# A change to a kernel

A Trainium2 kernel in raw Bass. Each change is traced through the code before it is run; then its result is given, and at the end why.

## The inputs

From the reference program:

~~~python
D_MODEL = 1024
BATCH = 1
SEQ = 256
DEPTH = 2
N_MIXERS = 2
MLA_HEADS = 8
MLA_Q_RANK = 384
MLA_KV_RANK = 256
MLA_NOPE_DIM = 128
MLA_ROPE_DIM = 64
MLA_V_DIM = 128
ROPE_THETA = 10000.0
MOBA_HEADS = 8
MOBA_HEAD_DIM = D_MODEL // MOBA_HEADS
MOBA_BLOCK = 256
MOBA_TOP_K = 3
REL_BUCKETS = 32
REL_MAX_DISTANCE = 1024
D_FF = 4 * D_MODEL
Q_BLOCK = 128
RMS_EPS = 1e-6
N_MLA_LAYERS = (DEPTH + 1) // 2
N_MOBA_LAYERS = DEPTH // 2
DEPTH_2 = 1
GRID_W = 64
CTX_LEN = 256
EPS = 1e-6
NA_HEADS = 8
HEAD_DIM = 64
NA_WIDTH = NA_HEADS * HEAD_DIM
NA_ROWS = 8
NA_COLS = 16
SSD_HEADS = 8
SSD_HEAD_DIM = 64
SSD_WIDTH = SSD_HEADS * SSD_HEAD_DIM
SSD_GROUPS = 2
SSD_STATE = 128
SSD_CONV = 3
SSD_CHUNK = 128
GN = SSD_GROUPS * SSD_STATE
XBC_WIDTH = SSD_WIDTH + 2 * GN
MIX_WIDTH = NA_WIDTH + SSD_WIDTH
IN_WIDTH = 3 * NA_WIDTH + SSD_WIDTH + XBC_WIDTH + 2 * SSD_HEADS
D_FF_2 = 2816
FFN_CONV = 3
_drawn_inputs = setup_inputs
def setup_inputs(seed=0):
    out = dict(first_inputs(seed))
    for name, value in second_inputs(seed + 1).items():
        if name != "x":
            out[name + "_2"] = value
    return out
def setup_inputs(seed=0):
    import zlib
    import numpy as np
    out = dict(_drawn_inputs(seed))
    spreads = {}
    factors = {'mla_q_a_norm': 5.154,
     'mla_kv_a_norm': 3.461,
     'mla_q_nope_norm': 5.835,
     'mla_q_rope_norm': 8.0,
     'mla_k_nope_norm': 7.248,
     'mla_k_rope_norm': 8.0,
     'moba_q_norm': 8.0,
     'moba_k_norm': 8.0,
     'ctx_2': 5.284,
     'ada_b_2': 4.563,
     'norm1_w_2': 3.671,
     'rpb_2': 8.0,
     'ssd_conv_b_2': 57.518,
     'a_log_2': 3.469,
     'ssd_d_2': 64.0,
     'ssd_norm_w_2': 5.502,
     'norm2_w_2': 3.37,
     'ffn_conv_b_2': 35.345}
    for name, (base, spread) in spreads.items():
        noise = np.random.default_rng([zlib.crc32(name.encode()), seed]).standard_normal(out[name].shape)
        drawn = base * np.exp(spread * noise) if base else spread * noise
        out[name] = __import__('jax').numpy.asarray(drawn.astype(out[name].dtype))
    for name, factor in factors.items():
        out[name] = (out[name] * factor).astype(out[name].dtype)
    return out
~~~

## The kernel

This version passes the check below. Parts that the changes do not touch are left out, as marked.

~~~python
import math
from contextlib import ExitStack
import numpy as np
import concourse.bass as bass
from concourse import mybir
F32 = mybir.dt.float32
F32R = mybir.dt.float32r
I32 = mybir.dt.int32
ALU = mybir.AluOpType
ACT = mybir.ActivationFunctionType
AX = mybir.AxisListType
P = 128
# ... lines 13 to 16 left out
H = 8
QR, KVR, NOPE, ROPE, VD = 384, 256, 128, 64, 128
FF = 4096
BUCKETS = 32
# ... lines 21 to 29 left out
ROWS = dict(q_rope=ROPE, k_rope=ROPE, table=BUCKETS * H, dt_bias=16, a_log=16, ssd_d=8)
# ... lines 31 to 40 left out
GEMMS = [("mla_in", 4, 4, 2), ("mla_uq", 4, 8, 1), ("mla_ukv", 2, 8, 1), ("mla_o", 4, 4, 2), ("mlp0", 32, 16, 1),
         ("qkv", 12, 12, 2), ("moba_o", 4, 4, 2), ("mlp1", 32, 16, 1),
         ("dt", 1, 1, 1), ("xs", 2, 4, 1), ("bc", 2, 4, 1), ("q", 2, 2, 2), ("k", 2, 6, 1), ("z", 2, 2, 2),
         ("v", 2, 4, 2), ("out", 4, 4, 2), ("glu", 22, 22, 1)]
def alternate(steps):
    seq = [(0, 0), (0, 1), (1, 0)]
    for s in range(1, steps):
        seq += [(0, s + 1)] if s + 1 < steps else []
        seq.append((1, s))
    return seq
SMALL = [("h0", 4), ("cT", 3), ("kpe", 1), ("qn", 4), ("kn", 4), ("qp", 2), ("att0", 24), ("m0", 4), ("d0", 4),
         ("h1", 4), ("q1", 4), ("k1", 4), ("att1", 24), ("m1", 4), ("d1", 4), ("hx", 4),
         ("cum", 1), ("cumcol", 1), ("later", 1), ("xsrow", 5), ("state", 2), ("cb", 2),
         ("nq", 2), ("nk", 2), ("na", 32), ("seg", 8), ("yoff", 4), ("yT", 2), ("m2", 4), ("d2", 4)]
def plan():
# ... lines 56 to 61 left out
    for name, n, units, group in GEMMS:
        first_chunk[name], first_unit[name] = chunk, unit
        if name in MLPS:
            for is_down, step in alternate(n // 2):
                if not is_down:
                    released.append(("gemm", unit + step + 1))
                elif step < n // 2 - 1:
# ... lines 69 to 72 left out
        else:
            per = units * group // n
            for j in range(n):
# ... lines 76 to 78 left out
                else:
                    released.append(("gemm", unit + per * (j // group + 1)))
        chunk += n
        unit += units
        if name == "mlp1":
            first_unit["ada"], first_unit["hc"] = unit, unit + 5
            unit += 9
        if name == "v":
            first_unit["na_o"], first_unit["y"] = unit, unit + 4
            unit += 6
# ... lines 89 to 95 stand in the diff
HID0 = dict(mlp0=0, mlp1=16, glu=32)
def causal_order():
    seq = [("S", 0), ("S", 1), ("S", 2)]
    for h in range(H):
        seq.append(("P", h))
        if h + 3 < H:
            seq.append(("S", h + 3))
        seq.append(("O", h))
    return seq, {x: n for n, x in enumerate(seq)}
def window_order():
    seq = [("S", 0), ("S", 1), ("S", 2)]
    for i in range(2 * H):
        seq.append(("P", i))
        if i + 3 < 2 * H:
            seq.append(("S", i + 3))
        if i % 2 == 0 and i:
            seq.append(("O", i // 2 - 1))
    seq.append(("O", H - 1))
    units, n = {}, 0
    for kind, i in seq:
# ... lines 116 to 118 left out
    return seq, units
def spread(ap, at, n):
    dims = [list(x) for x in ap.ap]
    dims.insert(1 + at, [0, n])
    return bass.AP(ap.tensor, ap.offset, dims)
def program(nc, weights, x_in, ctx_in, cols_in, rows_in, consts_in, select_in, pos_col_in, pos_row_in, rpb_in, gates_dram,
            final_dram, out):
    with ExitStack() as stack:
# ... lines 127 to 141 left out
        stat = sbuf("stat", [P, 384])
# ... lines 143 to 170 left out
        q0 = view(arena, 0, 2, H * 192)
        kv = view(arena, 3072, 2, H * 256)
# ... lines 173 to 235 left out
        dve_step, act_step, pool_step = sem("dve_step"), sem("act_step"), sem("pool_step")
# ... lines 237 to 240 left out
        sq_ready, sq_used = sem("squares_ready"), sem("squares_used")
# ... lines 242 to 260 left out
        def gemm_gone(eng, u):
            eng.wait_ge(gemm_free[u % 4], u // 4 + 1)
# ... lines 263 to 266 left out
        class Steps:
            def __init__(self, eng, semaphore):
                self.eng, self.sem, self.n, self.turn = eng, semaphore, 0, 0
            def step(self, ins):
                ins.then_inc(self.sem, 1)
                self.n += 1
            def settle(self):
                self.eng.wait_ge(self.sem, self.n + self.turn)
            def enter(self, i, per, first=0):
                self.turn, self.per, self.before = per * i - per * first if first else per * i, per, self.n
            def leave(self, turns):
                assert self.n == self.before + self.per
                self.turn, self.n = 0, self.before + self.per * turns
        seq_c, unit_c = causal_order()
        seq_w, unit_w = window_order()
        def released(eng, c, i=None, per=0):
            kind, value = RELEASED[c]
            semaphore = {"gemm": gemm_ready, "down": down_used, "small": small_ready}[kind]
            eng.wait_ge(semaphore, value if i is None else per * i + value)
# ... lines 286 to 297 left out
        def _(sp):
# ... lines 299 to 309 left out
            def load_loop(name, a, pitch, turns):
                with sp.Fori(0, turns) as i:
                    for j in range(pitch):
                        load(name, a + j, i, pitch)
            def load_mlp(name, turns):
                for j in range(3):
                    load(name, j)
                load_loop(name, 3, 8, turns)
                for j in range(3 + 8 * turns, weights[name].shape[0]):
                    load(name, j)
            for name in ("mla_in", "mla_uq", "mla_ukv", "mla_o"):
                load_all(name)
            load_mlp("mlp0", 3)
            load_loop("qkv", 0, 4, 3)
            load_all("moba_o")
            sp.wait_ge(gemm_ready, GU["mlp1"])
            sp.dma_start(ctx, ctx_in).then_inc(ctx_in_sb, 16)
            load_mlp("mlp1", 3)
# ... lines 328 to 352 left out
            with sp.Fori(0, 4) as i:
# ... lines 354 to 365 left out
            sp.wait_ge(stored, 32)
        @block.gpsimd
        def _(pool):
            pool.memset(half[:, :], -0.5).then_inc(pool_step, 1)
            pool.wait_ge(pool_step, 1)
            def roots(first, last):
                for n in range(first, last):
# ... lines 373 to 403 stand in the diff
                if u >= 4:
                    pe.wait_ge(small_free[u % 4], u // 4)
            def gemm_start(u, i=None):
                if u >= 4:
                    pe.wait_ge(gemm_free[u % 4], u // 4 if i is None else i + u // 4)
            def weights_in(c, i=None, pitch=0):
                pe.wait_ge(lo_ready, c + 1 if i is None else pitch * i + (c + 1))
# ... lines 411 to 449 left out
            def rows_gemm(name, chunks, kts, width, piece, lhs, group=1):
                per = len(lhs) * (width // piece)
                for j in range(0, chunks, group):
                    rows_units(GC[name] + j, GU[name] + per * (j // group), kts, width, piece, lhs, group)
# ... lines 454 to 463 left out
            def mlp(name, steps, tiles, turns, after=None):
                c0, u0, d0 = GC[name], GU[name], SU[MLPS[name]]
                seq = alternate(steps)
# ... lines 467 to 469 left out
                def down(n, s, i=None):
# ... lines 471 to 473 left out
                    for half_ in range(2):
                        for t in range(2):
                            for k in range(tiles):
                                kt = (s % 2) * 2 + k
                                ins = product(sbank(d0 + 2 * half_ + t)[:, :], act_pair(1, kt, t * P, P),
# ... lines 479 to 485 left out
                for n in range(3):
                    if n == 2:
                        for u in range(d0, d0 + 4):
                            small_start(u)
                    (down if seq[n][0] else up)(n, seq[n][1])
                with pe.Fori(0, turns) as i:
                    for n in range(3, 11):
                        (down if seq[n][0] else up)(n, seq[n][1], i)
                for n in range(3 + 8 * turns, len(seq)):
                    (down if seq[n][0] else up)(n, seq[n][1])
                    if after:
                        after(n)
            def causal_attention(name, scores, value, count):
                for kind, h in seq_c:
# ... lines 500 to 503 left out
                    elif kind == "P":
# ... lines 505 to 517 left out
            rows_gemm("mla_in", 4, 4, 352, 352, rows_of(0), 2)
# ... lines 519 to 524 left out
            rows_gemm("mla_uq", 4, 3, 384, 384, rows_of(1))
            rows_gemm("mla_ukv", 2, 2, 1024, 512, rows_of(1, 3))
            pe.wait_ge(heads_normed, 1)
            flip(SU["kpe"], [(P * t, kpe2[:, t, :]) for t in range(2)])
            for n in range(4):
                flip(SU["qn"] + n, [(T * a + P * t, q0[:, t, (2 * n + a) * 192:(2 * n + a) * 192 + NOPE])
                                    for a in range(2) for t in range(2)])
            for n in range(4):
                flip(SU["kn"] + n, [(T * a + P * t, kv[:, t, (2 * n + a) * 256:(2 * n + a) * 256 + NOPE])
# ... lines 534 to 548 left out
            causal_attention("att0", scores0, lambda t, h: kv[:, t, h * 256 + NOPE:(h + 1) * 256], 0)
            for h in range(H):
                small_gone(pe, SU["att0"] + unit_c[("O", h)])
            rows_gemm("mla_o", 4, 4, 512, 512, rows_of(1), 2)
            rows_to_cols("m0", 1)
            pe.wait_ge(act_lo, LO["m0"])
            mlp("mlp0", 16, 2, 3)
            rows_to_cols("h1", 2)
            pe.wait_ge(act_lo, LO["h1"])
            with pe.Fori(0, 3) as i:
# ... lines 559 to 574 left out
            rows_gemm("moba_o", 4, 4, 512, 512, rows_of(1), 2)
# ... lines 576 to 600 left out
            mlp("mlp1", 16, 2, 3, ada_and_context)
# ... lines 602 to 687 left out
            for u in (GU["k"] + 2, GU["k"] + 5):
                gemm_gone(pe, u)
            for u in range(GU["v"], GU["v"] + 4):
                gemm_gone(pe, u)
            for kind, i in seq_w:
# ... lines 693 to 699 left out
                elif kind == "P":
# ... lines 701 to 758 left out
            for p in range(4):
                gemm_gone(pe, GU["na_o"] + p)
# ... lines 761 to 765 left out
            d0 = SU["d2"]
# ... lines 767 to 769 left out
            def down(s, i=None):
# ... lines 771 to 773 left out
                for half_ in range(2):
                    for t in range(2):
                        ins = product(sbank(d0 + 2 * half_ + t)[:, :], act_pair(1, at, t * P, P),
# ... lines 777 to 784 left out
            for u in range(d0, d0 + 4):
                small_start(u)
            down(0)
            with pe.Fori(0, 5) as i:
# ... lines 789 to 793 left out
        def _(act):
# ... lines 795 to 807 left out
            def used(c, i=None, pitch=0):
                per = {"gemm": 4, "down": pitch // 2}.get(RELEASED[c][0], 0)
                released(act, c, i, per)
                if c + 2 < CHUNKS:
                    split_hi(c + 2, i, pitch)
# ... lines 813 to 826 left out
            def cols_hi(name, which=0):
                for n in range(4):
                    if which:
                        gemm_gone(act, GU[name] + n)
                    else:
                        small_gone(act, SU[name] + n)
                    copy(tokens_of(which, 0, 4 * (n % 2), n // 2), quarters_of(n)).then_inc(act_hi, 1)
            def x_squares(units, ns, small=False, gated=None):
                for n in ns:
                    if gated is None:
                        (small_gone if small else gemm_gone)(act, units + n)
                    else:
                        act.wait_ge(x_added, gated + n + 1)
                    t, a = n % 2, 512 * (n // 2)
                    act.activation(xn[:, t, a:a + 512], x[:, t, a:a + 512], ACT.Square,
                                   accum_out=stat[:, 72 + n:73 + n]).then_inc(x_sq, 1)
            def norm_second_tile(root):
                act.wait_ge(roots_ready, root)
# ... lines 845 to 851 stand in the diff
                c0, seq = GC[name], alternate(steps)
                def chunk(n, i=None):
                    used(c0 + n, i, 8)
                    if not seq[n][0]:
                        hidden(seq[n][1], i)
                    if beside:
                        beside(n, i)
                for n in range(3):
                    chunk(n)
# ... lines 861 to 867 stand in the diff
            act.wait_ge(params_in, 80)
            act.activation(sc[:, :, :], col("c", 0, 16).rearrange("p (a b) -> p a b", a=2), ACT.Silu)\
                .then_inc(silu_c, 1)
            cols_hi("h0")
            act.wait_ge(angles, 1)
# ... lines 873 to 879 stand in the diff
                small_out(act, SU["cT"] + n)
                for f in range(fs):
                    k = 2 * n + f
# ... lines 883 to 893 stand in the diff
                        act.wait_ge(sq_used, n - 1)
                    w = 192 if each == 192 else NOPE
                    src = gbank(u)[:, 0:2 * each].rearrange("p (a b) -> p a b", a=2)[:, :, 0:w]
                    sq = att[:, 512 * (n % 2):512 * (n % 2) + 2 * w].rearrange("p (a b) -> p a b", a=2)
                    act.activation(sq, src, ACT.Square).then_inc(sq_ready, 1)
                    copy(dst[:, t, 2 * each * p:2 * each * (p + 1)], gbank(u)[:, 0:2 * each])\
                        .then_inc(gemm_free[u % 4], 1)
                    n += 1
            small_empty(SU["kpe"], kpT, T)
            for n in range(4):
                pair_empty(SU["qn"] + n, pair(qnT, n), col("q_nope"))
            for n in range(4):
# ... lines 906 to 911 stand in the diff
                    act.wait_ge(max_ready, count + h + 1)
                    for tile, a, n in ((1, 0, 256), (0, 256, 128)):
                        ins = act.activation(att[:, 1024 + 512 * b + a:1024 + 512 * b + a + n],
                                             att[:, 512 * b + a:512 * b + a + n], ACT.Exp,
                                             bias=stat[:, 56 + 2 * b + tile:57 + 2 * b + tile],
                                             accum_out=stat[:, 60 + 2 * b + tile:61 + 2 * b + tile])
                    ins.then_inc(exp_done, 1)
# ... lines 919 to 933 left out
            def all_used(name, n):
                for j in range(n):
                    used(GC[name] + j)
            def t5_terms_of(n, i=None):
                b = n - 1
                if b < 1:
                    return
                k = 0 if i is None else i
                act.wait_ge(t5_above, 8 * k + b)
                if b >= 2:
                    act.wait_ge(pool_step, 40 * k + (5 * (b - 2) + 1))
                for h in range(3, H):
                    ins = copy(t5_term(b, h), above(b), deltas[:, bass.ds(8 * H * k + (H * b + h), 1)])
                ins.then_inc(t5_terms, 1)
            def square_relu(name, beside=None):
                def hidden(s, i=None):
                    u = GU[name] + s
                    act.activation(relu_t[:, s % 2, :], gbank(u)[:, :], ACT.Relu).then_inc(gemm_free[u % 4], 1)
                    act.wait_ge(gemm_free[u % 4], u // 4 + 1 if i is None else i + (u // 4 + 1))
                    act.activation(acts[:, 1, 0, 512 * (s % 2):512 * (s % 2) + 512], relu_t[:, s % 2, :], ACT.Square)\
# ... lines 954 to 966 stand in the diff
                    used(c0 + j, i, 4)
                    for m in range(j - 1, j + 1) if j % 2 else ():
                        u = u0 + m
                        gemm_out(act, u, i)
                        act.wait_ge(sq_used, 4 * i + (15 + m))
                        act.activation(att[:, 512 * (m % 2):512 * (m % 2) + 512], gbank(u)[:, :], ACT.Square)\
                            .then_inc(sq_ready, 1)
                        copy(qkv[:, m % 2, bass.ds(i * 1024 + 512 * (m // 2), 512)], gbank(u)[:, :])\
                            .then_inc(gemm_free[u % 4], 1)
            for j in range(4):
                used(c0 + 8 + j)
                for m in range(j - 1, j + 1) if j % 2 else ():
                    empty(u0 + 8 + m, qkv[:, m % 2, 2048 + 512 * (m // 2):2560 + 512 * (m // 2)])
            for n in range(4):
                pair_empty(SU["q1"] + n, pair(q1T, n), col("moba_q"))
            for n in range(4):
# ... lines 983 to 995 stand in the diff
            act.activation(stat[:, 80:96], row("a_log"), ACT.Exp).then_inc(a_exp, 1)
            act.wait_ge(sp_u, 1)
            act.activation(tmp(4), tmp(3), ACT.Ln).then_inc(sp_ln, 1)
            conv_units = [(GU["xs"] + f, xsT[:, f, :], 512) for f in range(4)] \
                + [(GU["bc"] + g, BT[:, g, :], 512) for g in range(2)] \
                + [(GU["bc"] + 2 + g, CT[:, g, :], 256) for g in range(2)]
            for j in range(4):
                used(GC["xs"] + j)
# ... lines 1004 to 1008 left out
                for n in (2 * j, 2 * j + 1):
                    u, y, m = conv_units[n]
                    gemm_gone(act, u)
                    act.activation(y, y, ACT.Silu).then_inc(conv_act, 1)
            all_used("q", 2)
            for j in range(2):
                used(GC["k"] + j)
# ... lines 1016 to 1019 left out
            all_used("z", 2)
# ... lines 1021 to 1024 left out
            all_used("v", 2)
# ... lines 1026 to 1061 left out
                small_gone(act, SU["seg"] + h)
                act.activation(E[:, h % 2, :], E[:, h % 2, :], ACT.Exp).then_inc(seg_exp, 1)
            for n in range(2):
                u = SU["yT"] + n
                small_out(act, u)
                for a in range(2):
                    k = 4 + 2 * n + a
                    ins = copy(acts[:, 1, 0, k * T:(k + 1) * T], sbank(u)[:, T * a:T * (a + 1)],
# ... lines 1070 to 1077 stand in the diff
                bb = cols[:, bass.ds(4 * k + (CA["fconv_b"] + s), 1)]
                released(act, GC["glu"] + s, i, 4)
                act.activation(gact[:, b, :], gbank(u)[:, 0:T], ACT.Identity, scale=w, bias=bb).then_inc(glu_mid, 1)
                if s + 2 < KF2:
                    split_hi(GC["glu"] + s + 2, i, 4)
                act.wait_ge(glu_taps, 4 * k + (s + 1))
                act.activation(gact[:, b, :], gact[:, b, :], ACT.Silu).then_inc(glu_act, 1)
                act.wait_ge(gemm_free[u % 4], u // 4 + 1 + k)
# ... lines 1086 to 1091 left out
            with act.Fori(0, 4) as i:
# ... lines 1093 to 1096 left out
            x_squares(SU["d2"], range(4), gated=4)
        @block.vector
        def _(v):
            st = Steps(v, dve_step)
            step, settle = st.step, st.settle
            roots = []
            def inverse_rms(at, widths):
                a = at
                for n, width in widths:
                    ins = v.tensor_scalar(stat[:, a:a + n], stat[:, a:a + n], 1.0 / width, EPS, ALU.mult, ALU.add)
                    a += n
                    if (n, width) != widths[-1] or a - at != sum(w[0] for w in widths):
                        step(ins)
                ins.then_inc(means_ready, 1)
                roots.append((at, a))
                assert roots[-1] == ROOTS[len(roots) - 1]
                v.wait_ge(roots_ready, len(roots))
# ... lines 1114 to 1116 left out
            def norm_rows(src, dst, junk):
# ... lines 1118 to 1120 left out
                inverse_rms(0, [(2, D)])
                for t in range(2):
                    v.tensor_scalar(dst[:, t, :], src[:, t, :], stat[:, t:t + 1], None, ALU.mult).then_inc(normed, 1)
            def sum_squares_of_x(norm):
# ... lines 1125 to 1127 left out
                inverse_rms(0, [(2, D)])
# ... lines 1129 to 1136 left out
            def used(c, i=None, pitch=0):
                if c + 2 < CHUNKS:
                    split_lo(c + 2, i, pitch)
            def all_used(name, n):
                for j in range(n):
                    used(GC[name] + j)
            def cols_scale(name, n, gain, shift=None, large=False):
# ... lines 1144 to 1148 left out
                g = spread(gain[:, k:k + 4], 1, P)
                if shift is None:
                    v.tensor_tensor(dst, src, g, ALU.mult).then_inc(free, 1)
                else:
                    step(v.tensor_tensor(dst, src, g, ALU.mult))
                    settle()
                    v.tensor_tensor(dst, dst, spread(shift[:, k:k + 4], 1, P), ALU.add).then_inc(free, 1)
# ... lines 1156 to 1179 left out
            def add_units(units, ns, small=False, gate=None):
# ... lines 1181 to 1191 left out
                for n in ns:
                    (small_gone if small else gemm_gone)(v, units + n)
                if gate is not None:
                    for n in ns:
                        half, t = n // 2, n % 2
                        dst = x[:, t, 512 * half:512 * (half + 1)]
                        v.tensor_tensor(dst, dst, att[:, 512 * n:512 * (n + 1)], ALU.add).then_inc(x_added, 1)
# ... lines 1199 to 1205 stand in the diff
                c0, seq = GC[name], alternate(steps)
                def chunk(n, i=None):
                    used(c0 + n, i, 8)
                    if not seq[n][0]:
                        hidden(seq[n][1], i)
                    if beside:
                        beside(n, i)
                for n in range(3 + 8 * peel):
                    chunk(n)
                with v.Fori(peel, turns) as i:
                    st.enter(i, per, peel)
# ... lines 1217 to 1223 stand in the diff
            v.wait_ge(x_in_sb, 16)
            norm_rows(x, xn, xn)
            v.wait_ge(params_in, 80)
            split_lo(0)
            split_lo(1)
            cols_out("h0", col("attn_norm", 0, 8))
            ang, turns, cosines, sines = (bias[:, a:a + 64] for a in (0, 64, 128, 192))
# ... lines 1231 to 1235 left out
            step(v.tensor_scalar(turns, ang, 1.0 / (2 * math.pi), MAGIC, ALU.mult, ALU.add))
            settle()
            step(v.tensor_scalar(turns, turns, MAGIC, None, ALU.subtract))
            settle()
            rest = 2 * math.pi
            for bits in (3, 14, 34):
                part_ = math.floor(rest * 2 ** (bits + 2)) / 2 ** (bits + 2) if bits < 34 else rest
                rest -= part_
                step(v.scalar_tensor_tensor(ang, turns, -part_, ang, ALU.mult, ALU.add))
                settle()
            pi32 = 3.1415925
            step(v.tensor_scalar(sines, ang, pi32, -pi32, ALU.min, ALU.max))
            settle()
# ... lines 1249 to 1255 stand in the diff
            for s_, (a, n) in enumerate(widths):
                for t in range(2):
                    sum_squares(proj[:, t, a:a + n], xn[:, t, a:a + n], 2 + 2 * s_ + t)
            settle()
            inverse_rms(2, [(2, n) for _, n in widths])
            for s_, (a, n) in enumerate(widths[:2]):
                for t in range(2):
# ... lines 1263 to 1268 left out
            kp = [proj[:, t, QR + KVR:QR + KVR + ROPE] for t in range(2)]
# ... lines 1270 to 1273 left out
            kpv = proj[:, :, QR + KVR:QR + KVR + ROPE]
            kt = [view(att, 2048 + 64 * k, 2, 32) for k in range(4)]
            for k, (a, r) in enumerate(((0, 0), (1, 1), (1, 0), (0, 1))):
                step(v.tensor_tensor(kt[k], kpv[:, :, 32 * a:32 * a + 32], rot[:, r, :, :], ALU.mult))
            settle()
            step(v.tensor_tensor(kpe2[:, :, 0:32], kt[0], kt[1], ALU.subtract))
            step(v.tensor_tensor(kpe2[:, :, 32:64], kt[2], kt[3], ALU.add))
            settle()
# ... lines 1282 to 1293 stand in the diff
                at = (8 if n < 8 else 40) + 8 * t + 2 * p
                if n < 8:
                    step(v.tensor_reduce(stat[:, at + 16:at + 18], sq[:, :, NOPE:192], AX.X, ALU.add))
# ... lines 1297 to 1309 stand in the diff
            step(v.tensor_tensor(qp, qp, spread(stat[:, 24:40], 1, ROPE), ALU.mult))
            settle()
            step(v.tensor_tensor(qp, qp, spread(row("q_rope"), 0, 16), ALU.mult))
            settle()
            qr = q0[:, :, :].rearrange("p t (h d) -> p t h d", d=192)
            xr = xn[:, :, 0:512].rearrange("p t (h d) -> p t h d", d=64)
            tm = [view(att, 2048 + 512 * k, 2, 8, 32) for k in range(4)]
            for k, (a, r) in enumerate(((0, 0), (1, 1), (1, 0), (0, 1))):
                for t in range(2):
                    step(v.tensor_tensor(tm[k][:, t], qr[:, t, :, NOPE + 32 * a:NOPE + 32 * a + 32],
                                         spread(rot[:, r, t, :], 0, 8), ALU.mult))
            settle()
            for t in range(2):
                step(v.tensor_tensor(xr[:, t, :, 0:32], tm[0][:, t], tm[1][:, t], ALU.subtract))
                ins = v.tensor_tensor(xr[:, t, :, 32:64], tm[2][:, t], tm[3][:, t], ALU.add)
                if t:
# ... lines 1326 to 1331 stand in the diff
                    u = SU[name] + unit_c[("S", h)]
                    small_out(v, u)
                    lg = att[:, 512 * b:512 * b + 384]
                    v.scalar_tensor_tensor(lg, sbank(u)[:, 0:384], scale, bias_of(h), ALU.mult, ALU.add)\
                        .then_inc(small_free[u % 4], 1)
                    small_gone(v, u)
                    step(v.tensor_reduce(stat[:, 57 + 2 * b:58 + 2 * b], lg[:, 0:256], AX.X, ALU.max, negate=True))
# ... lines 1339 to 1356 left out
                    if h < H:
                        logits(h)
                    if 1 <= h <= H:
                        normalise(h - 1)
                    if h >= 2:
                        head_lo(h - 2)
            causal_attention("att0", 1.0 / math.sqrt(NOPE + ROPE), lambda h: const("causal"), 0)
# ... lines 1364 to 1369 stand in the diff
                    v.wait_ge(gemm_free[u % 4], u // 4 + 1 if i is None else i + (u // 4 + 1))
                    step(v.tensor_tensor(square_t[:, b, :], relu_t[:, b, :], relu_t[:, b, :], ALU.mult))
                    settle()
                    v.wait_ge(hidden_hi, HID0[name] + s + 1 if i is None else 4 * i + (HID0[name] + s + 1))
                    v.tensor_tensor(acts[:, 1, 1, 512 * b:512 * b + 512], square_t[:, b, :],
                                    acts[:, 1, 0, 512 * b:512 * b + 512].bitcast(F32), ALU.subtract)\
                        .then_inc(act_lo, 1)
# ... lines 1377 to 1387 left out
            def bucket_step(b, i=None):
                if b == 0:
                    return
                k = 0 if i is None else i
                settle()
                if b > 2:
                    v.wait_ge(t5_terms, 8 * k + (b - 2))
                v.tensor_scalar(above(b), dist, const("thresholds")[:, bass.ds(8 * k + b, 1)], None, ALU.is_ge)\
                    .then_inc(t5_above, 1)
                v.wait_ge(t5_above, 8 * k + b)
                for h in range(3):
                    acc = bias[:, 384 * h:384 * h + 384]
                    step(v.scalar_tensor_tensor(acc, above(b), deltas[:, bass.ds(8 * H * k + (H * b + h), 1)], acc,
                                                ALU.mult, ALU.add))
            mlp("mlp0", 16, 3, 28, square_relu("mlp0"), bucket_step)
# ... lines 1403 to 1408 stand in the diff
                    for m in range(j - 1, j + 1) if j % 2 else ():
                        v.wait_ge(sq_ready, 4 * i + (17 + m))
                        sq = att[:, 512 * (m % 2):512 * (m % 2) + 512].rearrange("p (a b) -> p a b", a=4)
                        v.tensor_reduce(stat[:, bass.ds(8 * i + (8 + 16 * (m % 2) + 4 * (m // 2)), 4)], sq, AX.X,
                                        ALU.add).then_inc(sq_used, 1)
            used(GC["qkv"] + 8)
            v.wait_ge(sq_used, 24)
            inverse_rms(8, [(32, P)])
            for u in range(8):
                gemm_gone(v, GU["qkv"] + u)
            for t in range(2):
                used(GC["qkv"] + 9 + t)
                qk = qkv[:, t, 0:2 * D].rearrange("p (h d) -> p h d", d=P)
                ins = v.tensor_tensor(qk, qk, spread(stat[:, 8 + 16 * t:24 + 16 * t], 1, P), ALU.mult)
                if t:
                    ins.then_inc(heads_normed, 1)
                else:
                    step(ins)
            used(GC["qkv"] + 11)
            v.wait_ge(pool_step, 5 * (BUCKETS - 1) + 1)
            causal_attention("att1", 1.0 / math.sqrt(P), lambda h: bias[:, 384 * h:384 * h + 384], H)
# ... lines 1430 to 1435 stand in the diff
            def ada_half(n, i=None):
                if not 3 <= n < 3 + 24:
                    return
                k = 0 if i is None else i
                chunk, half_ = (n - 3) // 2, (n - 3) % 2
                v.wait_ge(ada_in[half_], 64 * k + 16 * (chunk + 1))
                if half_:
# ... lines 1443 to 1464 left out
            def ada_and_context(n):
                u = GU["ada"]
                if n == 29:
# ... lines 1468 to 1472 left out
                    gemm_gone(v, u)
# ... lines 1474 to 1482 left out
                    for m in range(4):
                        cols_scale("hc", m, adac[:, 64:72], adac[:, 32:40], True)
            mlp("mlp1", 16, 3, 28, square_relu("mlp1"), ada_half, peel=1, after=ada_and_context)
            add_units(SU["d1"], range(4), small=True)
            norm_x(4)
            for n in range(4):
                cols_lo("hc", n, 1)
# ... lines 1490 to 1495 stand in the diff
            u = GU["dt"]
            gemm_out(v, u)
            v.tensor_tensor(z_.rearrange("p (a b) -> p a b", a=4), gbank(u)[:, 0:64].rearrange("p (a b) -> p a b", a=4),
                            spread(row("dt_bias"), 0, 4), ALU.add).then_inc(gemm_free[u % 4], 1)
            gemm_gone(v, u)
            v.scalar_tensor_tensor(az, z_, -1.0, z_, ALU.mult, ALU.max).then_inc(sp_abs, 1)
            v.wait_ge(sp_exp, 1)
# ... lines 1503 to 1517 left out
            v.scalar_tensor_tensor(stat[:, 160:224].rearrange("p (a b) -> p a b", a=4), dt.rearrange("p (a b) -> p a b", a=4),
                                   -1.0, spread(stat[:, 80:96], 0, 4), ALU.mult, ALU.mult).then_inc(dA_ready, 1)
            conv_units = [(GU["xs"] + f, xsT[:, f, :], 2) for f in range(4)] \
                + [(GU["bc"] + g, BT[:, g, :], 2) for g in range(2)] + [(GU["bc"] + 2 + g, CT[:, g, :], 1) for g in range(2)]
            for n, (u, y, m) in enumerate(conv_units):
                if n % 2 == 0:
                    used(GC["xs"] + n // 2)
# ... lines 1525 to 1535 left out
            for n, (u, t, at, heads_) in enumerate(rotated):
                if n == 0:
                    all_used("q", 2)
                elif n in (2, 4):
                    used(GC["k"] + n // 2 - 1)
# ... lines 1541 to 1543 left out
                for k, (a, r) in enumerate(((0, 0), (1, 1), (1, 0), (0, 1))):
                    ins = v.tensor_tensor(tm[k], src[:, :, 32 * a:32 * a + 32],
                                          spread(grid[:, 64 * t + 32 * r:64 * t + 32 * r + 32], 0, heads_), ALU.mult)
# ... lines 1547 to 1551 left out
                gemm_gone(v, u)
# ... lines 1553 to 1560 left out
            all_used("z", 2)
            all_used("v", 2)
# ... lines 1563 to 1577 left out
            for t in range(2):
                for d in range(2):
                    v.tensor_tensor(xw[:, t, d, :].rearrange("p (h q) -> p h q", q=64),
                                    cxsr[:, t, :].rearrange("p (h q) -> p h q", q=64),
                                    spread(wl[:, t, d, :], 1, 64), ALU.mult).then_inc(xw_ready, 1)
# ... lines 1583 to 1664 left out
            for t in range(2):
                step(v.tensor_tensor(heads(yrow[:, t, :]), heads(xsr[:, t, :]), spread(row("ssd_d"), 1, 64), ALU.mult))
            settle()
            for t in range(2):
# ... lines 1669 to 1671 left out
                gemm_gone(v, u)
                for d in range(2):
# ... lines 1674 to 1677 left out
                    v.tensor_tensor(heads(tm), heads(sbank(u)[:, :]), spread(stat[:, c:c + 8], 1, 64), ALU.mult)\
# ... lines 1679 to 1687 left out
            inverse_rms(0, [(2, NA)])
            for t in range(2):
                ins = v.tensor_scalar(yrow[:, t, :], yrow[:, t, :], stat[:, t:t + 1], None, ALU.mult)
                if t:
                    ins.then_inc(normed, 1)
                else:
                    step(ins)
            for n in range(2):
                scaled_lo("yT", n, 4 + 2 * n, 2, col("ssd_norm", 2 * n, 2), HI0["yT"] + n + 1)
# ... lines 1697 to 1702 stand in the diff
                for tap in (0, 2):
                    w = cols[:, bass.ds(12 * k + (CA["fconv_w"] + 3 * s + tap), 1)]
                    y = gact[:, b, 1:T] if tap == 0 else gact[:, b, 0:T - 1]
                    src = gbank(u)[:, 0:T - 1] if tap == 0 else gbank(u)[:, 1:T]
                    if tap:
                        settle()
                    ins = v.scalar_tensor_tensor(y, src, w, y, ALU.mult, ALU.add)
# ... lines 1710 to 1725 left out
            with v.Fori(0, 4) as i:
# ... lines 1727 to 1738 left out
def t5_thresholds():
    n = np.arange(1, 4096)
    exact = BUCKETS // 2
    large = exact + (np.log(n.astype(np.float32) / np.float32(exact)) / np.float32(math.log(1024 / exact))
                     * np.float32(BUCKETS - exact)).astype(np.int32)
    bucket = np.where(n < exact, n, np.minimum(large, BUCKETS - 1))
    return np.array([0] + [n[bucket >= b][0] for b in range(1, BUCKETS)], np.float32)
# ... lines 1746 to 1770 left out
def kernel(**inputs):
# ... lines 1772 to 1786 left out
    weights = {
        "mla_in": chunks(g["mla_w_in"][0], 4, 352), "mla_uq": chunks(g["mla_w_uq"][0], 3, 384),
        "mla_ukv": chunks(g["mla_w_ukv"][0], 2, 1024), "mla_o": chunks(g["mla_w_o"][0], 4, 512),
        "mlp0": mlp(0), "qkv": chunks(g["moba_w_qkv"][0], 4, 512), "moba_o": chunks(g["moba_w_o"][0], 4, 512),
        "mlp1": mlp(1), "ada": np.ascontiguousarray(ada), "dt": chunks(w2[:, 3072:], 8, 16),
# ... lines 1792 to 1852 left out
~~~

## The check

Each version is built for the chip and then run in the instruction-level simulator with its race detector on. The run must end, and the outputs must be finite and agree with the reference within bounds. A version can fail by a data race, a semaphore race, a deadlock, NaN or inf, wrong values, a read of memory that it has not written, or a refusal by the build. The simulator fills memory that was never written with NaN and refuses most reads of bytes that still belong to an earlier tile.

## Change 1, to the kernel above

~~~diff
--- before.py
+++ after.py
@@ -89,7 +89,7 @@
     return first_chunk, first_unit, released, small
 MLPS = {"mlp0": "d0", "mlp1": "d1"}
 GC, GU, RELEASED, SU = plan()
-ROOTS = [(0, 2), (2, 8), (8, 56), (0, 2), (0, 2), (8, 40), (0, 2), (0, 2), (0, 2), (0, 2), (0, 2), (0, 2)]
+ROOTS = [(0, 2), (2, 8), (8, 40), (40, 56), (0, 2), (0, 2), (8, 40), (0, 2), (0, 2), (0, 2), (0, 2), (0, 2), (0, 2)]
 HI0 = dict(h0=0, cT=4, m0=7, h1=11, m1=15, hc=19, hx=23, yT=27, m2=29)
 LO = dict(h0=4, m0=8, h1=28, m1=32, hc=52, hx=56, m2=60)
 LO0 = dict(mlp0=8, mlp1=32, glu=60)
@@ -373,31 +373,33 @@
                     a, b = ROOTS[n]
                     pool.wait_ge(means_ready, n + 1)
                     pool.tensor_tensor(stat[:, a:b], stat[:, a:b], half[:, 0:b - a], ALU.pow).then_inc(roots_ready, 1)
-            roots(0, 4)
+            roots(0, 5)
             pool.wait_ge(t5_start, 1)
             def add_terms(b, i=None):
                 pool.wait_ge(t5_terms, b if i is None else 2 * i + b)
                 for h in range(3, H):
                     acc = bias[:, 384 * h:384 * (h + 1)]
                     pool.tensor_tensor(acc, acc, t5_term(b, h), ALU.add).then_inc(pool_step, 1)
-            with pool.Fori(0, (BUCKETS - 2) // 2) as i:
+            with pool.Fori(0, (BUCKETS - 4) // 2) as i:
                 add_terms(1, i)
                 pool.wait_ge(pool_step, 10 * i + 6)
                 add_terms(2, i)
                 pool.wait_ge(pool_step, 10 * i + 11)
-            add_terms(BUCKETS - 1)
-            pool.wait_ge(pool_step, 5 * (BUCKETS - 1) + 1)
-            roots(4, 6)
+            roots(5, 6)
+            for b in range(BUCKETS - 3, BUCKETS):
+                add_terms(b)
+                pool.wait_ge(pool_step, 5 * b + 1)
+            roots(6, 7)
             pool.wait_ge(small_ready, SU["att1"] + 24)
             for j in range(2):
                 pool.dma_start(bias[:, 2048 * j:2048 * j + 2048], weights["ada"][j]).then_inc(ada_in[j], 16)
-            roots(6, 8)
+            roots(7, 9)
             with pool.Fori(1, 12) as i:
                 for u in range(2):
                     pool.wait_ge(ada_used, 2 * i + (u - 1))
                     pool.dma_start(bias[:, 2048 * u:2048 * u + 2048], weights["ada"][2 * i + u])\
                         .then_inc(ada_in[u], 16)
-            roots(8, len(ROOTS))
+            roots(9, len(ROOTS))
         @block.tensor
         def _(pe):
             def small_start(u):
@@ -845,7 +847,8 @@
                 copy(xn[:, 1, :], x[:, 1, :], stat[:, 1:2]).then_inc(x_normed[1], 1)
             def project_to_x(name, gated=None):
                 for j in range(4):
-                    used(GC[name] + j)
+                    if j < 3:
+                        used(GC[name] + j)
                     if j % 2:
                         x_squares(GU[name], (j - 1, j), gated=gated)
             def mlp(name, steps, turns, hidden, beside=None):
@@ -861,7 +864,7 @@
                 with act.Fori(0, turns) as i:
                     for n in range(3, 11):
                         chunk(n, i)
-                for n in range(3 + 8 * turns, len(seq)):
+                for n in range(3 + 8 * turns, len(seq) - 1):
                     chunk(n)
             split_hi(0)
             split_hi(1)
@@ -873,7 +876,8 @@
             act.activation(rot[:, :, :, :].rearrange("p a b c -> p (a b c)"), bias[:, 128:256], ACT.Sin)\
                 .then_inc(rotations, 1)
             for n in range(4):
-                used(GC["mla_in"] + n)
+                if n < 3:
+                    used(GC["mla_in"] + n)
                 for t in range(2 * (n % 2)):
                     empty(GU["mla_in"] + n - 1 + t, proj[:, t, 352 * (n // 2):352 * (n // 2) + 352], 352)
             for n, fs in enumerate((2, 2, 1)):
@@ -883,11 +887,12 @@
                     ins = copy(acts[:, 1, 0, k * T:(k + 1) * T], sbank(SU["cT"] + n)[:, f * T:(f + 1) * T],
                                col("c_norm", k, 1))
                 ins.then_inc(act_hi, 1)
+            used(GC["mla_in"] + 3)
             n = 0
             for name, dst, each, per in (("mla_uq", q0, 192, 2), ("mla_ukv", kv, 256, 4)):
                 for m in range(8):
                     u, t, p = GU[name] + m, m % 2, m // 2
-                    if m % per == 0:
+                    if m % per == 0 and (name, m) != ("mla_ukv", 4):
                         used(GC[name] + m // per)
                     gemm_out(act, u)
                     if n >= 2:
@@ -906,6 +911,7 @@
                 pair_empty(SU["kn"] + n, pair(knT, n), col("k_nope"))
             for n in range(2):
                 pair_empty(SU["qp"] + n, pair(qpT, n))
+            used(GC["mla_ukv"] + 1)
             def causal_attention(name, count):
                 def probabilities(h):
                     b = h % 2
@@ -954,13 +960,16 @@
                         .then_inc(hidden_hi, 1)
                 mlp(name, 16, 3, hidden, beside)
             project_to_x("mla_o")
-            norm_second_tile(4)
+            norm_second_tile(5)
             cols_hi("m0")
+            used(GC["mla_o"] + 3)
             square_relu("mlp0", t5_terms_of)
+            x_squares(SU["d0"], range(4), True)
+            norm_second_tile(6)
+            cols_hi("h1")
+            used(GC["mlp0"] + 31)
+            t5_terms_of(BUCKETS - 1)
             t5_terms_of(BUCKETS)
-            x_squares(SU["d0"], range(4), True)
-            norm_second_tile(5)
-            cols_hi("h1")
             c0, u0 = GC["qkv"], GU["qkv"]
             with act.Fori(0, 2) as i:
                 for j in range(4):
@@ -983,13 +992,15 @@
                 pair_empty(SU["k1"] + n, pair(k1T, n), col("moba_k"))
             causal_attention("att1", H)
             project_to_x("moba_o")
-            norm_second_tile(7)
+            norm_second_tile(8)
             cols_hi("m1")
+            used(GC["moba_o"] + 3)
             square_relu("mlp1")
             x_squares(SU["d1"], range(4), True)
             cols_hi("hc", 1)
-            norm_second_tile(9)
+            norm_second_tile(10)
             cols_hi("hx")
+            used(GC["mlp1"] + 31)
             used(GC["dt"])
             act.wait_ge(sp_abs, 1)
             act.activation(tmp(2), tmp(1), ACT.Exp, scale=-1.0).then_inc(sp_exp, 1)
@@ -1070,8 +1081,9 @@
                                col("ssd_norm", 2 * n + a, 1))
                 ins.then_inc(act_hi, 1)
             project_to_x("out", 0)
-            norm_second_tile(11)
+            norm_second_tile(12)
             cols_hi("m2")
+            used(GC["out"] + 3)
             def glu(s, i=None):
                 u, b, k = GU["glu"] + s, s % 2, 0 if i is None else i
                 w = cols[:, bass.ds(12 * k + (CA["fconv_w"] + 3 * s + 1), 1)]
@@ -1199,7 +1211,8 @@
                     v.wait_ge(x_added, 4 * gate + max(ns) + 1)
             def project_to_x(name, gate=None):
                 for j in range(4):
-                    used(GC[name] + j)
+                    if j < 3:
+                        used(GC[name] + j)
                     if j % 2:
                         add_units(GU[name], (j - 1, j), gate=gate)
             def mlp(name, steps, turns, per, hidden, beside=None, peel=0, after=None):
@@ -1217,7 +1230,7 @@
                     for n in range(3, 11):
                         chunk(n, i)
                 st.leave(turns - peel)
-                for n in range(3 + 8 * turns, len(seq)):
+                for n in range(3 + 8 * turns, len(seq) - 1):
                     chunk(n)
                     if after:
                         after(n)
@@ -1249,7 +1262,7 @@
             step(v.scalar_tensor_tensor(cosines, sines, -1.0, sines, ALU.mult, ALU.min))
             settle()
             v.tensor_scalar(cosines, cosines, math.pi / 2, None, ALU.add).then_inc(angles, 1)
-            all_used("mla_in", 4)
+            all_used("mla_in", 3)
             for u in range(4):
                 gemm_gone(v, GU["mla_in"] + u)
             widths = ((0, QR), (QR, KVR), (QR + KVR, ROPE))
@@ -1282,12 +1295,21 @@
             step(v.tensor_copy(kpe2[:, :, 64:128], kpe2[:, :, 0:64]))
             for n, fs in enumerate((2, 2, 1)):
                 scaled_lo("cT", n, 2 * n, fs, col("c_norm", 2 * n, fs), HI0["cT"] + n + 1)
+            used(GC["mla_in"] + 3)
+            qh = q0[:, :, :].rearrange("p t (h d) -> p (t h) d", d=192)
+            kh = kv[:, :, :].rearrange("p t (h d) -> p (t h) d", d=256)
             for n in range(16):
                 t, p = n % 2, n % 8 // 2
                 if n < 8 and n % 2 == 0:
                     used(GC["mla_uq"] + n // 2)
-                elif n % 4 == 0:
-                    used(GC["mla_ukv"] + (n - 8) // 4)
+                elif n == 8:
+                    used(GC["mla_ukv"])
+                    v.wait_ge(sq_used, 8)
+                    settle()
+                    inverse_rms(8, [(16, NOPE), (16, ROPE)])
+                    for u in range(8):
+                        gemm_gone(v, GU["mla_uq"] + u)
+                    step(v.tensor_tensor(qh[:, :, 0:NOPE], qh[:, :, 0:NOPE], spread(stat[:, 8:24], 1, NOPE), ALU.mult))
                 v.wait_ge(sq_ready, n + 1)
                 w = 192 if n < 8 else NOPE
                 sq = att[:, 512 * (n % 2):512 * (n % 2) + 2 * w].rearrange("p (a b) -> p a b", a=2)
@@ -1297,13 +1319,9 @@
                 v.tensor_reduce(stat[:, at:at + 2], sq[:, :, 0:NOPE], AX.X, ALU.add).then_inc(sq_used, 1)
             v.wait_ge(sq_used, 16)
             settle()
-            inverse_rms(8, [(16, NOPE), (16, ROPE), (16, NOPE)])
+            inverse_rms(40, [(16, NOPE)])
             for u in range(8):
-                gemm_gone(v, GU["mla_uq"] + u)
                 gemm_gone(v, GU["mla_ukv"] + u)
-            qh = q0[:, :, :].rearrange("p t (h d) -> p (t h) d", d=192)
-            kh = kv[:, :, :].rearrange("p t (h d) -> p (t h) d", d=256)
-            step(v.tensor_tensor(qh[:, :, 0:NOPE], qh[:, :, 0:NOPE], spread(stat[:, 8:24], 1, NOPE), ALU.mult))
             v.tensor_tensor(kh[:, :, 0:NOPE], kh[:, :, 0:NOPE], spread(stat[:, 40:56], 1, NOPE), ALU.mult)\
                 .then_inc(heads_normed, 1)
             qp = qh[:, :, NOPE:192]
@@ -1326,6 +1344,7 @@
                     ins.then_inc(heads_normed, 1)
                 else:
                     step(ins)
+            used(GC["mla_ukv"] + 1)
             def causal_attention(name, scale, bias_of, count):
                 def logits(h):
                     b = h % 2
@@ -1364,6 +1383,7 @@
             project_to_x("mla_o")
             norm_x(1)
             cols_out("m0", col("mlp_norm", 0, 8))
+            used(GC["mla_o"] + 3)
             def square_relu(name):
                 def hidden(s, i=None):
                     u, b = GU[name] + s, s % 2
@@ -1403,6 +1423,8 @@
             add_units(SU["d0"], range(4), small=True)
             norm_x(2)
             cols_out("h1", col("attn_norm", 8, 8))
+            used(GC["mlp0"] + 31)
+            bucket_step(BUCKETS - 1)
             with v.Fori(0, 2) as i:
                 for j in range(4):
                     used(GC["qkv"] + j, i, 4)
@@ -1430,6 +1452,7 @@
             project_to_x("moba_o")
             norm_x(3)
             cols_out("m1", col("mlp_norm", 8, 8))
+            used(GC["moba_o"] + 3)
             v.wait_ge(ctx_in_sb, 16)
             norm_rows(ctx, ctx, xn)
             v.wait_ge(silu_c, 1)
@@ -1490,6 +1513,7 @@
             for g in range(4):
                 gemm_gone(v, GU["ada"] + 1 + g)
             cols_out("hx", adac[:, 48:56], adac[:, 0:8])
+            used(GC["mlp1"] + 31)
             z_, az, ez, uz, lz, se, mk = (tmp(k) for k in range(7))
             dt = stat[:, 96:160]
             used(GC["dt"])
@@ -1697,6 +1721,7 @@
             project_to_x("out", 0)
             norm_x(5)
             cols_out("m2", adac[:, 56:64], adac[:, 16:24])
+            used(GC["out"] + 3)
             def glu(s, i=None):
                 u, b, k = GU["glu"] + s, s % 2, 0 if i is None else i
                 v.wait_ge(glu_mid, 4 * k + (s + 1))
~~~

### Trace

1. Hunks in order.
- `ROOTS`: (8, 56) splits into (8, 40) and (40, 56), giving 13 entries.
- Pool: `roots` ranges are renumbered; the T5 loop runs 14 trips; root 5 is served before terms 29, 30 and 31.
- ACT: the last `used` of mla_in, mla_ukv, mla_o, mlp0, moba_o, mlp1 and out moves later. `mlp` stops before its last chunk. `t5_terms_of(31)` and `(32)` move after `cols_hi("h1")`. `norm_second_tile` numbers rise by one.
- DVE: the same `used` moves, plus an early query norm at n == 8. `bucket_step(31)` moves after `cols_out("h1")`. `mlp` also drops the last `beside` and `after`.

2. Do the root numbers agree? DVE calls `inverse_rms` in this order: x (0,2) is 1; (2,8) is 2; (8,40) is 3; (40,56) is 4; `norm_x(1)` is 5; `norm_x(2)` is 6; the qkv (8,40) is 7; `norm_x(3)` is 8; ctx is 9; `norm_x(4)` is 10; the NA norm is 11; `norm_x(5)` is 12; the remaining entry is 13. ACT waits for 5, 6, 8, 10 and 12, which match. Pool's ranges 0-5, 5-6, 6-7, 7-9 and 9-13 cover every entry once. `half[:, 0:b - a]` gets narrower than before.

3. The steps inside `inverse_rms(8, [(16, NOPE), (16, ROPE)])`: the first scalar op is stepped. The second equals `widths[-1]` with a - at = 32, so it carries `means_ready`. The single-width call at 40 carries it directly. The assertion sees (8,40), then (40,56).

4. Are the sums ready at n == 8? Turns 0 to 7 write stat 8:24 with `sq_used`, and stat 24:40 with `step`. The lines `v.wait_ge(sq_used, 8)` and `settle()` cover both. ACT needs only `sq_used` 6 to finish query unit 7, so `gemm_gone` for units 4 to 11 is reachable. At n = 8 ACT waits `sq_used` 7 and at n = 9 it waits 8, both already given. ACT writes kv while DVE scales q0; the views are 0..3071 and 3072 onward, hence disjoint. The later key sums use 40:56, not 8:40.

5. Who orders the early nope product before PE flips qn? PE waits `heads_normed` 1, attached to the later key product on DVE. The Trainium skill's TensorE page gives VectorE a strict FIFO, so the product is complete by that increment. The rope product reads stat 24:40 after `roots_ready` 3.

6. Chunk order. Numbers: mla_in 0-3, mla_uq 4-7, mla_ukv 8-9, mla_o 10-13, mlp0 14-45, qkv from 46. `used(c)` splits c + 2.
- DVE and ACT both call 0, 1, 2, then 3 after cT, 4 to 7, 8, then 9 after the heads, then 10 to 12, and 13 after m0.
- cT needs only the mla_in results. Chunk 4 is split by `used(2)`, and 5 by `used(3)` before the mla_uq turns.
- Chunk 9 is split by `used(7)`, so the ukv units need nothing that moved. Chunk 11, split by `used(9)`, is first needed in mla_o.

7. Can moved `used(9)` form a cycle? ACT reaches it after the qp pairs, which need PE's flips and `heads_normed` 2. DVE gives that increment before its own `used(9)`. The first logits come after, and PE's scores need no chunk 11. No cycle shows. The internals of `split_hi` and `split_lo` are left out.

8. Did the removed release wait protect an operand? m0 goes into token buffer 0 while mla_o reads `rows_of(1)`, and x is complete only after all mla_o units are free. h1 follows all four d0 units, so the last down product is finished. m1, hx and m2 follow the same chain.

9. MLP tail. `alternate(16)` has 32 entries: index 29 is (0, 15), 30 is (1, 14), 31 is (1, 15). Dropping 31 loses no `hidden`. It loses `used(45)`, restored explicitly, and `beside(31)`. For mlp0 that is `t5_terms_of(31)` and `bucket_step(31)`, both restored. For mlp1 `ada_half(31)` returns at `if not 3 <= n < 3 + 24`. DVE `after(31)` is also lost. The printed case is `if n == 29:`; any later case is in left-out lines. A branch for 31 holding `cols_scale("hc", ...)` would starve ACT's `cols_hi("hc", 1)`. No printed line shows such a branch, so this stays a residual deadlock risk.

10. T5 by numbers. Each Pool trip ends with waits 10i + 6 and 10i + 11; the last, i = 13, ends at 141, term 28. ACT chunk 30 handles b = 29 and waits `pool_step` 5*27 + 1 = 136. After h1, b = 30 waits 141, available. Then b = 31 waits 146, which is term 29 and comes after `roots(5, 6)`. Root 5 needs `means_ready` 6 from `norm_x(2)`, which DVE reaches with `bucket_step(30)` needing only `t5_terms` 28. ACT gives 29 at chunk 30. `bucket_step(31)` needs 29, already given. Then ACT's wait for `t5_above` 31 is met. The T5 chain does not deadlock. Final Pool count is 156, exactly what DVE awaits before attention.

11. Are the last terms still safe during qkv? Formerly terms 29 to 31 were added before the h1 root, which held back qkv. Now Pool may read `t5_term(30)` and `t5_term(31)` while ACT writes `qkv` and `att[:, 0:1024]`. DVE may also read `above(31)` then. A shared address would be a data race. The placement of `t5_term` and `above` is left out, so no overlap is shown. Before q1T and k1T are written, root 7 follows Pool's wait for 156, which would cover an overlap there. The accumulated `bias` is read only after the explicit 156 wait.

12. Step counting on DVE: `bucket_step(31)` now lies outside `st.enter`/`leave`, at plain trace time, so `settle` uses the real n. The loop body 3 to 10 and its 28 steps are unchanged. Index 31 lay outside the loop before as well.

13. Weighing. The printed root numbers, chunk order and T5 counts are consistent. The riskiest new access is Pool's late read of `t5_term(31)`. Its result is closed by `v.wait_ge(pool_step, 5 * (BUCKETS - 1) + 1)`, but its source rests on an unseen placement. The second risk is the lost `after(31)`. The forecast is a pass, with a data race first among the alternatives and a deadlock second.

Verdict before the run: it passes the check (chance of passing: 60 in 100).

### Result

The version passed the check.

## Why change 1 passed

A near version deadlocked:

~~~text
DeadlockException: Deadlock detected!
simulate(): machine quiescent with 24 timeline(s) still parked — deadlock:
  core 0 I-1838: parked on SemWait { wait: SyncWait { sync_type: semaphore, id: 139, ant_name: Some("x_normed0"), wait_mode: sem_ge_imm, wait_value: Some(2), wait_reg: None }, receive_overhead_ns: 12 }
  core 0 I-531: parked on SemWait { wait: SyncWait { sync_type: semaphore, id: 125, ant_name: Some("t5_terms"), wait_mode: sem_ge_reg, wait_value: None, wait_reg: Some("Pool_tmp_528") }, receive_overhead_ns: 35 }
[cut]
~~~

From that version to this one:

~~~diff
--- before.py
+++ after.py
@@ -381,12 +381,14 @@
                     acc = bias[:, 384 * h:384 * (h + 1)]
                     pool.tensor_tensor(acc, acc, t5_term(b, h), ALU.add).then_inc(pool_step, 1)
-            with pool.Fori(0, (BUCKETS - 2) // 2) as i:
+            with pool.Fori(0, (BUCKETS - 4) // 2) as i:
                 add_terms(1, i)
                 pool.wait_ge(pool_step, 10 * i + 6)
                 add_terms(2, i)
                 pool.wait_ge(pool_step, 10 * i + 11)
-            add_terms(BUCKETS - 1)
-            pool.wait_ge(pool_step, 5 * (BUCKETS - 1) + 1)
-            roots(5, 7)
+            roots(5, 6)
+            for b in range(BUCKETS - 3, BUCKETS):
+                add_terms(b)
+                pool.wait_ge(pool_step, 5 * b + 1)
+            roots(6, 7)
             pool.wait_ge(small_ready, SU["att1"] + 24)
             for j in range(2):
~~~

The fragile place is the T5 handshake between Pool and ACT around the norm before `h1`. ACT's shortened `mlp` ends at chunk 30, so `t5_terms` stands at 29. Its 30th increment comes from `t5_terms_of(BUCKETS - 1)`, placed after `norm_second_tile(6)` and `cols_hi("h1")`. That norm needs the sixth root.

In the near version Pool's loop ran 15 trips. In the last, `add_terms(2, i)` waits for `t5_terms` of 2*14 + 2 = 30, before `roots(5, 7)`. ACT cannot give the 30th before the root, and Pool cannot give the root before the 30th. The message fits: one instruction is parked on `t5_terms` through the Pool register `Pool_tmp_528`, and another on `x_normed0` at 2. That the latter waits for the `h1` norm is likely; the message names no cycle.

Here the loop runs 14 trips and needs at most 28. `roots(5, 6)` then waits only for DVE's sixth mean, which depends on `bucket_step(30)` and `t5_terms` 28. Terms 29, 30 and 31 follow with `pool_step` waits 146, 151 and 156. ACT's late calls need 141 and 146, and DVE's final wait needs 156.

The deciding rule is in the code: no engine may wait, ahead of serving a root, for an increment that its consumer issues after that root.

On a chip. No chip run of this version is shown, and a pass in the simulator leaves that open.

The trace in hindsight. The forecast was right. Step 10 decided it, with the 28, 141, 146 and 156 counts and root 5 (counted from zero) ahead of term 29. Steps 7, 9 and 11 left doubts on omitted lines: the split bodies, a DVE `after(31)` branch and the placement of `t5_term` and `above`. The pass settles for the checker that the first two cause no deadlock and that the late reads raise no reported race; the placement itself stays unprinted.

To carry over. When the last calls of a producer loop are moved behind a norm, recount the semaphore value produced before it and check that the engine serving that norm's root waits for no more than that value first, dynamic loop trips included.
